# A change to a kernel

A Trainium2 kernel in raw Bass. Each change is traced through the code before it is run; then its result is given, and at the end why.

## The inputs

From the reference program:

~~~python
D_MODEL = 1024
BATCH = 1
SEQ = 512
DEPTH = 1
GRID_W = 64
CTX_LEN = 256
N_MIX_GROUPS = 4
D_GROUP = D_MODEL // N_MIX_GROUPS
D_MIX = N_MIX_GROUPS * D_GROUP
A_HEADS = 4
A_QK = 32
A_V = D_GROUP // A_HEADS
Q_BLOCK = 128
ROPE_BASE = 10000.0
B_HEADS = 4
B_DIM = D_GROUP // B_HEADS
WIN_R = 8
WIN_C = 16
POOL_SIZES = (2, 4, 8, 16)
POOL_CH = D_GROUP // len(POOL_SIZES)
HY_CH = D_GROUP
HY_ORDER = 2
HY_SHORT = 3
HY_BANDS = 16
HY_EMB = 1 + 2 * HY_BANDS
HY_HIDDEN = 64
HY_SIN_FREQ = 1.0
HY_MIN_DECAY = math.log(1e-2) / 1.5
HY_MAX_DECAY = math.log(1e-2) / 0.3
D_IN = 2 * A_HEADS * 2 * A_QK + A_HEADS * A_V + 3 * B_HEADS * B_DIM + D_GROUP + (HY_ORDER + 1) * HY_CH
N_EXPERTS = 16
N_EXPERT_GROUPS = 4
TOPK_GROUPS = 1
TOP_K = 2
D_EXPERT = 512
EPS = 1e-6
F32 = jnp.float32
DEPTH_2 = 2
N_META = 16
BLOCK = 128
META_PAD = BLOCK - N_META
RMS_EPS = 1e-6
NEG_INF = -1e30
LRU_WIDTH = D_MODEL // 2
LRU_HEADS = 8
LRU_BLOCK_W = LRU_WIDTH // LRU_HEADS
CONV_W = 4
LRU_C = 8.0
def setup_inputs(seed=0):
    out = dict(first_inputs(seed))
    for name, value in second_inputs(seed + 1).items():
        if name != "x":
            out[name + "_2"] = value
    return out
def setup_inputs(seed=0):
    import zlib
    import numpy as np
    out = dict(_drawn_inputs(seed))
    spreads = {}
    factors = {'a_lambda': 8.0,
     'b_rpb': 8.0,
     'mix_norm_ab_2': 3.708,
     'lru_b_a_2': 44.077,
     'lru_b_i_2': 32.54,
     'q_norm_2': 8.0,
     'k_norm_2': 8.0,
     'attn_sinks_2': 200.0,
     'mix_norm_ret_2': 75.863,
     'lru_conv_b_2': 4.927,
     'ffn_norm_2': 8.0}
    for name, (base, spread) in spreads.items():
        noise = np.random.default_rng([zlib.crc32(name.encode()), seed]).standard_normal(out[name].shape)
        drawn = base * np.exp(spread * noise) if base else spread * noise
        out[name] = jnp.asarray(drawn.astype(out[name].dtype))
    for name, factor in factors.items():
        out[name] = (out[name] * factor).astype(out[name].dtype)
    return out
~~~

## The kernel

This version passes the check below. Parts that the changes do not touch are left out, as marked.

~~~python
import math
from contextlib import ExitStack
import concourse.bass as bass
from concourse import mybir
ALU = mybir.AluOpType
ACT = mybir.ActivationFunctionType
AX_X = mybir.AxisListType.X
F32 = mybir.dt.float32
U32 = mybir.dt.uint32
I32 = mybir.dt.int32
P = 128
D = 1024
KT = D // P
S = 512
C = 256
META = 16
T2 = META + S
HALF2 = T2 // 2
NKEY = C + S
ST = S // P
NKT = NKEY // P
# ... lines 22 to 25 left out
EXPERTS = 16
# ... lines 27 to 39 left out
RING = 12
TILE = 1024
# ... lines 42 to 49 stand in the diff
    ("ret", 12 * RET_HEADS), ("ret_out", 16),
    ("ffn1", 2 * FFT + 24),
# ... lines 52 to 57 left out
START, N_TILES = {}, 0
for _name, _n in STREAM:
    START[_name] = N_TILES
# ... lines 61 to 73 left out
    at, out = 0, {}
# ... lines 75 to 79 left out
    def __init__(self, banks, order, after, released, order_step=0, free_step=0):
        self.bank, self.banks, self.order, self.after, self.released = banks[0], banks, order, after, released
        self.order_step, self.free_step = order_step, free_step
class Banks:
    def __init__(self):
        self.order = 0
# ... lines 86 to 88 left out
    def take(self, *banks):
        after = sorted({self.last[b] for b in banks if self.last[b] is not None})
        first = banks[0]
        self.releases[first] += 1
        p = Product(banks, self.order, after, self.releases[first])
        for b in banks:
            self.last[b] = (first, self.releases[first])
        self.order += 1
        return p
    def many(self, n, banks=tuple(range(8))):
        out = []
        for _ in range(n):
            out.append(self.take(banks[self.turn % len(banks)]))
            self.turn += 1
        return out
# ... lines 104 to 108 left out
        for bank in set(pattern):
# ... lines 110 to 140 left out
def plan():
# ... lines 142 to 144 left out
    r["f_h1"], r["f_h2"] = b.many(2, first_seven)
    r["f_h3"] = b.many(8, first_seven)
    r["x_sum"], r["ms_x"], r["f_sum"], r["f_norm"] = b.many(4, first_seven)
    r["f_spec"] = b.many(4, first_seven)
    r["mod1_rows"] = b.take(7)
# ... lines 150 to 172 stand in the diff
    def turned(s, kind):
        r["T", s, kind] = [b.take(5), b.take(6)]
    def weighed(s, kind):
        if s >= 0:
            r["PV", s, kind] = b.take(6)
    scores(0, "A")
    scores(0, "B")
    for s in range(len(STEPS)):
# ... lines 181 to 183 left out
        scores(s + 1, "B")
        turned(s, "B")
        if s % 2 == 1:
            r["out_1", s // 2] = b.take(7)
        weighed(s, "A")
# ... lines 189 to 206 stand in the diff
    r["before_jobs"] = b.settle()
    r["moe_out"] = b.many(8)
    r["ab_sum"], r["ms_ab"] = b.many(2)
# ... lines 210 to 262 left out
GROUPS = [(t, a) for t in range(5) for a in range(2)]
HALVES2 = [(0, HALF2), (HALF2, HALF2)]
QK_ORDER = [4, 0, 1, 2, 3]
# ... lines 266 to 283 left out
for _name, _n in (("ms_x", 1), ("ms_c", 1), ("ms_2", 1), ("ms_meta", 1), ("ms_ab", 1), ("ms_f", 1), ("qk_ms", 5),
                  (("ffn_ms", 0), 2), ("ms_ret", 2), (("ffn_ms", 1), 1)):
    _made += _n
# ... lines 287 to 298 stand in the diff
    c_off, c_n = offsets(CONST)
    f_off, f_n = offsets(FILTER)
    with ExitStack() as ctx:
        def sb(name, *shape):
            return ctx.enter_context(nc.sbuf_tensor(name, [P, *shape], F32))
        def sem(name):
            return ctx.enter_context(nc.semaphore(name))
        weights_and_work = sb("weights_and_work", RING * TILE + 23552)
        ring = weights_and_work[:, 0:RING * TILE].rearrange("p (r t) -> p r t", r=RING)
        arena = weights_and_work[:, RING * TILE:RING * TILE + 23552]
        x = sb("residual", KT, T2)
        h_flat = sb("normed", KT * NKEY)
# ... lines 311 to 315 left out
        ps = ctx.enter_context(nc.psum_tensor("products", [P, 8, 512], F32))
        h1 = h_flat[:, :].rearrange("p (k t) -> p k t", k=KT)
        h2 = h_flat[:, 0:KT * T2].rearrange("p (k t) -> p k t", k=KT)
        def par(name):
            o, n = s_off[name]
            return small[:, o:o + n]
# ... lines 322 to 324 left out
        def piece(of, at, *shape):
            n = math.prod(shape)
            v = of[:, at:at + n]
            if len(shape) == 2:
                v = v.rearrange("p (a b) -> p a b", a=shape[0])
            if len(shape) == 3:
                v = v.rearrange("p (a b c) -> p a b c", a=shape[0], b=shape[1])
            if len(shape) == 4:
                v = v.rearrange("p (a b c e) -> p a b c e", a=shape[0], b=shape[1], c=shape[2])
            return v
        con_flat = const[:, :]
        ident, ones, head_ones = con("ident"), con("ones"), con("head_ones")
# ... lines 337 to 339 left out
        silu_c = piece(tiny, 2, KT, 2)
        mod1 = piece(tiny, 18, 16, 2)
        gain1 = piece(tiny, 50, KT, 2)
        mod2 = tiny[:, 66:98]
# ... lines 344 to 365 left out
        ks = piece(arena, 2048, ST, 2, 256)
# ... lines 367 to 373 stand in the diff
        filt = piece(arena, 8192, ST, 2, 2, 256)
        diff = piece(arena, 12288, ST, 2, 256)
        arg = piece(arena, 14336, 3, S)
        sin1, sin2 = h_flat[:, 4736:5248], h_flat[:, 5248:5760]
        f_in = h_flat[:, 2048:2048 + f_n]
# ... lines 379 to 384 left out
        hy = piece(arena, 11276, 6, S)
        sig_t = piece(arena, 8192, 2, 2, 256)
        spec = piece(arena, 9216, 2, ST, 256)
        prod_t = piece(arena, 14348, 2, 2, 256)
# ... lines 389 to 395 stand in the diff
        pool_w = piece(arena, 17400, 2, P)
        aq = piece(arena, 0, 2, S)
        ak = piece(arena, 1024, 2, NKEY)
        bq = piece(arena, 2560, 2, S)
        bk = piece(arena, 3584, 2, NKEY)
        vals = piece(arena, 5120, NKT, 2, 256)
        o_tok = piece(arena, 8192, 2, 2, 256)
        prob_a = piece(arena, 9216, 2, NKEY)
        prob_b = arena[:, 10752:10752 + NKEY]
# ... lines 405 to 413 stand in the diff
        sq_a = piece(arena, 0, KT, T2)
        sq_2 = piece(arena, 17176, KT, S)
        mix_flat = mix[:, :, :].rearrange("p k t -> p (k t)")
        rows = piece(mix_flat, 0, ST, D)
        expert_w = [ring, piece(arena, 0, RING, TILE)]
# ... lines 419 to 439 left out
        zeros = h_flat[:, D:2 * D]
# ... lines 441 to 444 left out
        order, first, landing_e = (arena[:, a:a + EXPERTS] for a in (15640, 15656, 15672))
# ... lines 446 to 466 left out
        results = nc.dram_tensor("results", (2 * S + P, D), F32, kind="Internal").ap()
# ... lines 468 to 504 left out
        ret_t = [piece(mix_flat, 0, 4, HALF2), piece(h_flat, 4224, 4, HALF2), piece(mix_flat, 1056, 4, HALF2),
                 piece(mix_flat, 3168, 4, HALF2)]
        ret_sums = piece(arena, 14880, 2, 4, 512)
        part_r = [piece(arena, 22672, 3, HALF2), piece(h_flat, 5280, 3, HALF2)]
        out_t = [piece(arena, 8192 + 2048 * i, 8, S // 2) for i in range(3)]
# ... lines 510 to 517 stand in the diff
        act_step = sem("act_step")
        small_in, const_in, filter_in, x_in, ctx_in = (sem(n + "_in") for n in ("small", "const", "filter", "x", "ctx"))
        dft_in, att_in, swa_in, ret_in = (sem(n + "_in") for n in ("dft", "att", "swa", "ret"))
# ... lines 521 to 524 left out
        silu_ready = sem("silu_c_ready")
# ... lines 526 to 528 left out
        scaled = sem("h_scaled")
# ... lines 530 to 540 left out
        zero_set, results_zeroed, last_set = sem("zeros_set"), sem("results_zeroed"), sem("last_job_one_hot_set")
# ... lines 542 to 547 left out
        silu_out, hid_ready = sem("silu_ready"), sem("hidden_ready")
# ... lines 549 to 569 left out
        def bank(p, n=512):
            return ps[:, p.bank, 0:n]
# ... lines 572 to 579 left out
        def ready(eng, p, it=None):
            eng.wait_ge(done, plus(p.order + 1, p.order_step, it))
        def read(eng, p, it=None):
            eng.wait_ge(bank_free[p.bank], plus(p.released, p.free_step, it))
# ... lines 584 to 596 left out
        class Steps:
            def __init__(self, eng, step):
                self.eng, self.step, self.n, self.it, self.per = eng, step, 0, None, 0
            def link(self, ins):
                ins.then_inc(self.step, 1)
                self.n += 1
                self.eng.wait_ge(self.step, plus(self.n, self.per, self.it))
            def loop(self, it, per):
                self.it, self.per, self.first = it, per, self.n
            def end(self, turns):
                assert self.n - self.first == self.per, (self.n - self.first, self.per)
                self.n += self.per * (turns - 1)
# ... lines 609 to 626 stand in the diff
                    sp.wait_ge(sem_, value)
                sp.dma_start(ring[:, n % RING, :], d["weights"][n]).then_inc(landed[n % RING], 16)
            def stream(first, last):
                turns = (last - first) // RING
                if turns:
                    with sp.Fori(0, turns) as it:
                        for s in range(RING):
                            n = first + s
                            sem_, value = read_by(n - RING)
                            sp.wait_ge(sem_, it * RING + value)
                            sp.dma_start(ring[:, n % RING, :], d["weights"][it * RING + n]).then_inc(landed[n % RING], 16)
                for n in range(first + turns * RING, last):
                    load(n)
            before = START["ab_qk"]
            sp.dma_start(f_in[0:65, 0:FILTER_FIRST], d["filter"][0:65, 0:FILTER_FIRST]).then_inc(filter_in, 16)
            sp.wait_ge(small_in, 16)
            for n in range(RING):
                if n == 3:
                    sp.wait_ge(filter_rest_in, 16)
# ... lines 646 to 658 stand in the diff
                    sp.wait_ge(e_landed[slots[i]], 16)
                elif i < RING - 4:
                    sem_, value = read_by(before + i - RING)
# ... lines 662 to 681 left out
            with sp.Fori(2, EXPERTS) as it:
# ... lines 683 to 685 left out
                for i, s in enumerate(slots):
# ... lines 687 to 689 left out
                    sp.dma_start(weights_and_work[:, bass.ds(to + s * TILE, TILE)], d["experts"][e, i]).then_inc(e_landed[s], 16)
            sp.wait_ge(results_zeroed, 16 * 2 * ST)
            sp.wait_ge(y_stored, last * 16)
            for t in range(ST):
                for c in range(2):
                    at = (c * ST + t) * P
                    sp.dma_start(got[c][:, t, :], results[at:at + P, :]).then_inc(gathered[t], 16)
            sp.wait_ge(e_passed, n_jobs * EXPERT_TILES)
            for n in range(before, before + RING):
                sp.dma_start(ring[:, n % RING, :], d["weights"][n]).then_inc(landed[n % RING], 16)
# ... lines 700 to 702 left out
        def _(pool):
# ... lines 704 to 709 left out
            pool.dma_start(h1[:, :, 0:C], d["ctx"]).then_inc(ctx_in, 16)
            pool.dma_start(piece(arena, 4096, 4 * TILE), d["dft_half"]).then_inc(dft_in, 16)
            read(pool, r["f_spec"][-1])
            pool.wait_ge(conv_ready, 6)
# ... lines 714 to 733 stand in the diff
            def gather(job, before):
                pool.tensor_copy(gather_now, gather_i[:, job]).then_inc(passed, 1)
                waited(before)
                pool.indirect_dma_start(out=job_in, out_offset=None, in_=token_rows,
                                        in_offset=bass.IndirectOffsetOnAxis(ap=gather_now, axis=0)).then_inc(job_read, 16)
            def scatter(job, before):
                pool.tensor_copy(result_now, result_i[:, job]).then_inc(passed, 1)
                waited(before)
# ... lines 742 to 758 left out
            pool.wait_ge(results_zeroed, 16 * 2 * ST)
# ... lines 760 to 777 left out
            def v_weights(head):
                gain = par("norm_ret")
                for j in range(4):
                    n = START["ret"] + j
                    pool.wait_ge(landed[n % RING], 16 * (n // RING + 1 + head))
# ... lines 783 to 792 left out
        def _(pe):
            made = [0]
            tile_no = [0]
            def fill(p, it=None):
                for b, v in p.after:
                    pe.wait_ge(bank_free[b], plus(v, p.free_step, it))
            def finish(p, ins):
                assert p.order == made[0], (p.order, made[0])
                made[0] += 1
                ins.then_inc(done, 1)
            def weights(name, i, it=None):
                n = START[name] + i
                assert n == tile_no[0], (name, i, n, tile_no[0])
                tile_no[0] += 1
                pe.wait_ge(landed[n % RING], plus(16 * (n // RING + 1), 16, it))
                return ring[:, n % RING, :]
            def begin(ins):
                ins.then_inc(begun, 1)
            def linear(w, acts, products, pieces, before=None, it=None, tile_first=True):
                kt = w.shape[1]
                for j, (p, (at, n)) in enumerate(zip(products, pieces)):
                    fill(p, it)
                    for k in range(kt):
                        if before is not None and j == 0:
                            before(k)
                        m = pe.matmul(bank(p, n), w[:, k, :], acts[:, k, at:at + n], start=(k == 0), stop=(k == kt - 1))
                        if tile_first and j == 0 and k == 0:
                            begin(m)
                    finish(p, m)
            def k8(w):
                return w.rearrange("p (k m) -> p k m", k=KT)
# ... lines 824 to 837 left out
            def filters():
# ... lines 839 to 850 left out
                for i, p in enumerate(r["f_h3"]):
                    tt, half = i // 2, i % 2
# ... lines 853 to 876 left out
                w = dft_tile("dft_a")
# ... lines 878 to 880 left out
            def first_rows(first, last):
                p = r["mod1_rows"]
                if first == 0:
                    fill(p)
                    pe.wait_ge(silu_ready, 1)
                for i in range(first, last):
                    part, k = i % 2, i // 2
# ... lines 888 to 896 left out
            def group_sums(sq, p, n, base):
                fill(p)
                for k in range(KT):
                    pe.wait_ge(squares, base + k + 1)
                    o = 32 * (k % 4)
                    m = pe.matmul(ps[o:o + 32, p.bank, 0:n], ones[:, 0:32], sq[:, k, 0:n], start=(k < 4), stop=(k >= 4),
                                  skip_group_check=True)
                finish(p, m)
            def sum_groups(rows_, p, n, source):
# ... lines 906 to 911 stand in the diff
                for odd in range(2):
# ... lines 913 to 921 left out
            def modulation():
                w = dft_tile("dft_b")
# ... lines 924 to 927 left out
                for j in range(4):
                    m = pe.transpose(ps[:, p.bank, j * P:(j + 1) * P], mod_rows[:, j * P:(j + 1) * P], ident)
                finish(p, m)
# ... lines 931 to 940 stand in the diff
                            p = r["hy_t", o][2 * part + tt]
                            fill(p)
                            for c in range(2):
                                pe.wait_ge(folded, 4 * o + 2 * c + part + 1)
                                at = HALF * part + tt * P
                                m = pe.transpose(ps[:, p.bank, c * P:(c + 1) * P], fold[:, c, at:at + P], ident)
                            finish(p, m)
                def forward(o):
                    for kt in range(ST):
# ... lines 950 to 952 left out
                        for c in range(2):
                            part = (c + odd) % 2
# ... lines 955 to 976 left out
                sum_groups(c_rows, r["ms_c"], C, r["c_sum"])
# ... lines 978 to 986 left out
                inverse(1)
# ... lines 988 to 1008 stand in the diff
                    pe.wait_ge(att_in, 64)
                    pe.wait_ge(pooled, i + 1)
                    finish(p, pe.matmul(bank(p), pool_w[:, i, :], pool_y[:, i], start=True, stop=True))
# ... lines 1012 to 1018 left out
            def attentions():
                def scores(s, kind):
# ... lines 1021 to 1064 left out
                def out_1(s, i):
# ... lines 1066 to 1068 left out
                    if k == 0:
                        pe.wait_ge(landed[n % RING], 16 * (n // RING + 1))
# ... lines 1071 to 1096 left out
                for s in range(len(STEPS)):
# ... lines 1098 to 1102 left out
                    scores(s + 1, "B")
                    turn(s, "B")
                    out_1(s, 1)
                    weigh(s, "A")
# ... lines 1107 to 1125 stand in the diff
                for i in range(8):
                    if i % 2 == 0:
                        w = weights("w_out", i // 2).rearrange("p (m k c) -> p m k c", m=2, k=4)
                    p = r["w_out"][i]
                    fill(p)
                    for k in range(4):
                        m = pe.matmul(bank(p), w[:, i % 2, k], mix[:, k, 0:S], start=(k == 0), stop=(k == 3))
                        if i % 2 == 0 and k == 0:
# ... lines 1134 to 1142 stand in the diff
                    o = 32 * (k % 4)
                    pe.wait_ge(h_ready, 2 * KT + k + 1)
                    m = pe.matmul(ps[o:o + 32, p.bank, :], router_w[:, k, :], h2[:, k, 0:S], start=(k < 4), stop=(k >= 4),
                                  skip_group_check=True)
# ... lines 1147 to 1160 left out
                                  start=True, stop=True)
# ... lines 1162 to 1168 stand in the diff
                fill(p)
                pe.wait_ge(chosen, 1)
                pe.matmul(ps[:, p.bank, 0:(ST + 1) * EXPERTS], con("earlier"), picked.rearrange("p t e -> p (t e)"), start=True,
                          stop=False, skip_group_check=True)
# ... lines 1173 to 1187 left out
            def experts():
# ... lines 1189 to 1200 left out
                with pe.Fori(0, n_jobs) as it:
                    landing = pe.value_load(landing_i[0:1, bass.ds(it, 1)], min_val=16, max_val=16 * EXPERTS)
                    pe.wait_ge(job_turned, it * 2 + 2)
                    for side in range(2):
                        for pair in range(4):
                            s = slots[4 * side + pair]
                            pe.wait_ge(e_landed[s], landing)
                            for k in (2 * pair, 2 * pair + 1):
                                at = 512 * (k % 2)
                                for b in range(2):
                                    m = pe.matmul(ps[UNIT * b:UNIT * (b + 1), side, :], job_t[:, k, UNIT * b:UNIT * (b + 1)],
                                                  expert_w[b][:, s, at:at + 512], start=(k == 0), stop=(k == KT - 1),
                                                  skip_group_check=True)
# ... lines 1214 to 1216 left out
                    for half in range(2):
                        pe.wait_ge(hid_ready, it * 2 + half + 1)
# ... lines 1219 to 1221 left out
                    for k in range(4):
# ... lines 1223 to 1226 left out
                        for half in range(2):
                            for b in range(2):
                                m = pe.matmul(ps[UNIT * b:UNIT * (b + 1), 4 + half, :], hid_t[:, k, UNIT * b:UNIT * (b + 1)],
                                              expert_w[b][:, s, half * 512:(half + 1) * 512], start=(k == 0), stop=(k == 3),
                                              skip_group_check=True)
# ... lines 1232 to 1245 left out
                for k, p in enumerate(r["moe_out"]):
                    finish(p, pe.matmul(bank(p), job_out[:, k // 4, (k % 4) * P:(k % 4 + 1) * P], last_hot, start=False, stop=True,
                                        skip_group_check=True))
# ... lines 1249 to 1584 left out
        def _(act):
# ... lines 1586 to 1598 left out
            def copy(p, out, src, scale=1.0, it=None):
                ready(act, p, it)
                act.activation(out, src, ACT.Copy, scale=scale).then_inc(bank_free[p.bank], 1)
            def filters():
# ... lines 1603 to 1605 left out
                act.activation(silu_w[:, :, 0:2], par("c").rearrange("p (k v) -> p k v", k=KT), ACT.Silu).then_inc(silu_ready, 1)
# ... lines 1607 to 1637 left out
            def hyena():
# ... lines 1639 to 1642 left out
                def turned(o):
# ... lines 1644 to 1655 left out
                act.activation(rstd[:, T2:T2 + C], bank(p, C), ACT.Ln, bias=eps, scale=1.0 / 32).then_inc(bank_free[p.bank], 1)
                read(act, p)
                act.activation(rstd[:, T2:T2 + C], rstd[:, T2:T2 + C], ACT.Exp, scale=-0.5).then_inc(rstd_ready, 1)
# ... lines 1659 to 1661 left out
                for k in range(KT):
                    act.wait_ge(scaled, KT + k + 1)
                    act.activation(h1[:, k, 0:C], h1[:, k, 0:C], ACT.Identity, bias=mod1[:, k, 1:2]).then_inc(h_ready, 1)
            def projections():
# ... lines 1666 to 1671 stand in the diff
                for i in range(2):
                    copy(r["bq"][i], bq[:, i], bank(r["bq"][i]), DH ** -0.5)
                for i in range(2):
                    copy(r["bk"][2 * i], bk[:, i, C:], bank(r["bk"][2 * i]))
# ... lines 1676 to 1681 stand in the diff
                act.wait_ge(lam_arg, 1)
                act.activation(lam_t[:, 66:68], lam_t[:, 64:66], ACT.Exp).then_inc(lam_exp, 1)
                def exps(s, kind):
# ... lines 1685 to 1687 left out
                    act.wait_ge(max_a if kind == "A" else max_b, s + 1)
# ... lines 1689 to 1693 left out
                def turned(s, kind):
# ... lines 1695 to 1713 left out
                exps(0, "A")
# ... lines 1715 to 1717 left out
                    exps(s + 1, "A")
# ... lines 1719 to 1730 left out
            def router():
                squares_of(x[:, :, META:T2], sq_2, S, lambda k: read(act, r["w_out"][k]))
                root([r["ms_2"]], [(0, S)], rstd)
                for k in range(KT):
                    act.wait_ge(scaled, 2 * KT + k + 1)
                    act.activation(h2[:, k, 0:S], h2[:, k, 0:S], ACT.Identity, bias=mod2[:, 8 + k:9 + k]).then_inc(h_ready, 1)
# ... lines 1737 to 1742 left out
                act.activation(meta_sq, x[:, :, 0:META], ACT.Square, scale=D ** -0.5).then_inc(meta_squared, 1)
                act.wait_ge(gain_sq_set, 1)
                act.activation(gain_root, gain_sq, ACT.Ln, scale=1.0 / D).then_inc(gain_logs, 1)
# ... lines 1746 to 1748 left out
            def experts():
                act.wait_ge(jobs_ready, 1)
                n_jobs = act.value_load(n_jobs_i[0:1, 0:1], min_val=MIN_JOBS, max_val=MAX_JOBS)
                def turned(at, it):
# ... lines 1753 to 1979 left out
        def _(dve):
# ... lines 1981 to 1984 left out
            stt = dve.scalar_tensor_tensor
# ... lines 1986 to 1993 left out
            def norm(gain, src, dst, n, rs, sem_, root):
# ... lines 1995 to 2010 stand in the diff
                dve.memset(silu_w, 0.0)
# ... lines 2012 to 2015 left out
                dve.wait_ge(silu_ready, 1)
# ... lines 2017 to 2045 left out
                for k in range(KT):
                    tt_(h1[:, k, C:], x[:, k, META:T2], rstd[:, 0:S], ALU.mult).then_inc(scaled, 1)
            def mirrored(kt, c):
# ... lines 2049 to 2052 left out
                if c == 0:
                    stt(kc[:, kt], o, 0.5 / S, spec_e[:, kt, c], ALU.mult, ALU.add)
                    stt(kc[:, 2 + kt], o, -0.5 / S, spec_e[:, kt, c], ALU.mult, ALU.add).then_inc(bank_free[odd.bank], 1)
                else:
                    stt(ks[:, kt], o, 0.5 / S, spec_e[:, kt, c], ALU.mult, ALU.add)
                    stt(ks[:, 2 + kt], o, 0.5 / S, spec_e[:, kt, c], ALU.mult, ALU.subtract).then_inc(bank_free[odd.bank], 1)
            def modulation():
# ... lines 2060 to 2063 left out
                turned = ps[:, p.bank, :].rearrange("p (j g w) -> p g j w", j=4, g=4)[:, :, :, 0:2]
                add = bcast(par("ada_b")[:, 0:16].rearrange("p (g j) -> p g j", g=4), 3, 2)
                tt_(mod1.rearrange("p (g j) v -> p g j v", g=4), turned, add, ALU.add).then_inc(bank_free[p.bank], 1)
                read(dve, p)
                stt(gain1, mod1[:, 8:16], 1.0, bcast(par("norm1_g"), 2, 2), ALU.add, ALU.mult).then_inc(mod1_ready, 1)
                dve.wait_ge(mod1_ready, 1)
                for k in range(KT):
                    dve.wait_ge(scaled, k + 1)
                    ts(h1[:, k, C:], h1[:, k, C:], gain1[:, k, 0:1], mod1[:, k, 0:1], ALU.mult, ALU.add).then_inc(h_ready, 1)
                mirrored(1, 1)
                mirrored(1, 0)
            def hyena():
# ... lines 2076 to 2112 left out
                def gated(o):
                    for c, p in enumerate(r["hy_i", o]):
                        ready(dve, p)
                        stt(y_t, bank(p), conv_rs[:, 2 * o + c:2 * o + c + 1], skipped[:, c], ALU.mult, ALU.add).then_inc(bank_free[p.bank], 1)
# ... lines 2117 to 2134 left out
                dve.wait_ge(rstd_ready, ROOTS["ms_c"])
                for k in range(KT):
                    stt(h1[:, k, 0:C], h1[:, k, 0:C], gain1[:, k, 1:2], rstd[:, T2:T2 + C], ALU.mult, ALU.mult).then_inc(scaled, 1)
# ... lines 2138 to 2142 left out
            def projections():
# ... lines 2144 to 2180 left out
                al = par("a_lambda").rearrange("p (v c) -> p v c", v=4)
                link(tt_(lam_t[:, 0:64].rearrange("p (a c) -> p a c", a=2), al[:, 0:4:2], al[:, 1:4:2], ALU.mult))
# ... lines 2183 to 2188 stand in the diff
            def attentions():
# ... lines 2190 to 2203 left out
                def joined(s):
# ... lines 2205 to 2208 left out
                    stt(prob_a[:, 0], prob_a[:, 1], inv[:, 1:2], prob_a[:, 0], ALU.mult, ALU.add).then_inc(prob_ready, 1)
# ... lines 2210 to 2219 left out
                dve.memset(zeros, 0.0).then_inc(zero_set, 1)
# ... lines 2221 to 2223 left out
                maxima(0, "B")
# ... lines 2225 to 2231 stand in the diff
                        take_out(s // 2 - 1)
                    if s in OUT_AT:
                        head_norm(OUT_AT[s])
# ... lines 2235 to 2269 stand in the diff
                ts(gain_sq, gain_sq, EPS, None, ALU.add).then_inc(gain_sq_set, 1)
                tt_(gain_ab, par("final_g"), par("norm_ab"), ALU.mult)
                dve.memset(buffer_of[:, 0:EXPERTS // 2], 0.0)
                dve.memset(buffer_of[:, EXPERTS // 2:EXPERTS], float(RING * TILE))
                dve.memset(picked[:, ST], 0.0)
                dve.tensor_copy(router_w[:, :, 0:EXPERTS], par("router_w").rearrange("p (k e) -> p k e", k=KT))
# ... lines 2276 to 2282 stand in the diff
                shifted, e_, score, sel, gs, oh, tmp, selm, o1, o2 = (rt[j] for j in range(10))
# ... lines 2284 to 2324 left out
                link(tt_(col[10], col[8], col[9], ALU.add))
# ... lines 2326 to 2332 stand in the diff
                by_buffer = "p (h b) -> p b h"
# ... lines 2334 to 2361 left out
                for c in range(2):
                    half = slice(ST * c, ST * (c + 1))
                    tt_(slot_hot[:, half], bcast(lane, 1, ST), bcast(slot_of[:, half], 2, P), ALU.is_equal).then_inc(places, 1)
# ... lines 2365 to 2899 left out
    ones = np.ones((P, P))
# ... lines 2901 to 2920 left out
    on = (r < 16)[:, None]
# ... lines 2922 to 2957 left out
def lay_out(x, c, ctx, c_ctx, norm1_g, norm2_g, ada_w, ada_b, w_in, w_out, a_lambda, a_subln_g, b_rpb,
# ... lines 2959 to 2995 left out
    ada = ada0.reshape(KT, P, 6, TILE).transpose(2, 0, 1, 3).reshape(6 * KT, P, TILE)
    ada1 = alternate(ada[:KT], ada[KT:2 * KT])
    hy = tiles(w_in0[:, 1792:2560])
    mixers = np.concatenate([tiles(w_in0[:, a:a + 256]) for a in (0, 256, 768, 1024, 1536)])
    values = moving(np.concatenate([w_in0[:, 512:768], w_in0[:, 1280:1536]], 1))
# ... lines 3001 to 3008 left out
    ab_tiles = np.concatenate([tiles(ab[:, 0:1024]), tiles(ab[:, 1024:1536][:, q_cols]), tiles(ab[:, 1536:1664])])
    ab_v = tiles(ab[:, 1664:1792])
# ... lines 3011 to 3028 left out
                  tiles(ret[:, 1024 + h * 256:1280 + h * 256]), tiles(ret[:, 4096 + h * 512:4608 + h * 512])]
# ... lines 3030 to 3039 stand in the diff
        assert parts[name].shape == (n, P, TILE), (name, parts[name].shape)
    weights = np.concatenate([parts[name] for name, _ in STREAM], 0)
    small = {
        "c": np.stack([rows(np.asarray(c)[0]), rows(c_ctx)], 2), "norm1_g": rows(norm1_g), "norm2_g": rows(norm2_g),
# ... lines 3044 to 3094 left out
~~~

## The check

Each version is built for the chip and then run in the instruction-level simulator with its race detector on. The run must end, and the outputs must be finite and agree with the reference within bounds. A version can fail by a data race, a semaphore race, a deadlock, NaN or inf, wrong values, a read of memory that it has not written, or a refusal by the build. The simulator fills memory that was never written with NaN and refuses most reads of bytes that still belong to an earlier tile.

## Change 1, to the kernel above

~~~diff
--- before.py
+++ after.py
@@ -42,8 +42,7 @@
 STREAM = [
     ("mod1_a", 11), ("dft_a", 1),
     ("mod1_b", 5), ("dft_b", 1),
-    ("hyena", 6), ("mixers", 10), ("values", 4),
-    ("mod2", 36),
+    *((name, n) for i in range(16) for name, n in ((f"first_{i}", 1), (f"mod2_{i}", 2))), ("values", 4), ("out_1", 4),
     ("w_out", 4),
     ("ab_qk", 5), ("ab_values", 1), ("ab_x", 4), ("lru_gates", 1), ("ab_gate", 4), ("ab_out", 8),
     ("ffn0", 2 * FFT + 24),
@@ -150,23 +149,29 @@
     r["f_spec"] += b.many(2, first_seven)
     r["mod1"], = b.many(1, first_seven)
     r["f_spec"] += b.many(2, first_seven)
-    r["hy"] = b.many(3)
-    r["c_sum"], = b.many(1)
-    r["hy_t", 0] = b.many(4)
-    r["hy"] += b.many(1)
-    r["ms_c"], = b.many(1)
-    r["hy_f", 0] = b.many(4)
-    r["hy"] += b.many(1)
-    r["hy_i", 0] = b.many(2)
-    r["hy"] += b.many(1)
-    r["hy_t", 1] = b.many(4)
-    r["aq"] = b.many(1)
-    r["hy_f", 1] = b.many(4)
-    r["aq"] += b.many(1)
-    r["hy_i", 1] = b.many(2)
-    for name, n in (("ak", 4), ("rope", 4), ("bq", 2), ("bk", 4), ("pool", 2), ("v", NKT),
-                    ("pool_w", 2)):
-        r[name] = b.many(n)
+    first_six = tuple(range(6))
+    def six(n):
+        return b.many(n, first_six)
+    r["hy"] = six(3)
+    r["c_sum"], = six(1)
+    r["hy_t", 0] = six(4)
+    r["hy"] += six(1)
+    r["ms_c"], = six(1)
+    r["hy_f", 0] = six(4)
+    r["hy"] += six(1)
+    r["hy_i", 0] = six(2)
+    r["hy"] += six(1)
+    r["hy_t", 1] = six(4)
+    r["aq"] = six(1)
+    r["hy_f", 1] = six(4)
+    r["aq"] += six(1)
+    r["mod2_rows"] = [b.take(7)]
+    r["hy_i", 1] = six(2)
+    for name, n in (("ak", 4), ("rope", 4), ("bq", 2), ("bk", 4), ("pool", 2)):
+        r[name] = six(n)
+    r["mod2_rows"].append(b.take(6))
+    r["v"] = six(NKT)
+    r["mod2"], r["pool_w"] = six(2), six(2)
     def scores(s, kind):
         if s < len(STEPS):
             r["scores", s, kind] = b.take(0, 1, 2) if kind == "A" else b.take(3, 4)
@@ -189,18 +194,14 @@
         if s in OUT_AT:
             r["OT", OUT_AT[s]] = [b.take(5), b.take(6)]
     weighed(len(STEPS) - 1, "B")
-    r["mod2"] = [b.take(0)]
     r["OT", ST - 1] = [b.take(5), b.take(6)]
     b.turn = 1
     r["w_out"] = b.many(8)
-    r["mod2"] += b.many(1)
     r["ms_2"], = b.many(1)
-    r["mod2"] += b.many(1)
     r["router"], = b.many(1)
     r["rows"] = b.many(1)
     r["logits"], = b.many(1)
     r["rows"] += b.many(7)
-    r["mod2"] += b.many(1)
     r["rank"], = b.many(1)
     r["slots"], = b.many(1)
     r["ms_meta"], = b.many(1)
@@ -287,12 +288,8 @@
     ROOTS[_name] = _made
 MIXED_1 = 2
 MIXED_2 = MIXED_1 + 4
-def mod2_tile(j):
-    return 2 * (j % 2) + j // 16, j // 2 % 8
-def mod2_at(j):
-    return START["mod2"] + j + j // 8 + 1
 def out_1_at(m):
-    return START["mod2"] + 9 * (m // 2)
+    return START["out_1"] + m // 2
 def two_blocks(nc, d):
     r = plan()
     s_off, s_n = offsets(SMALL)
@@ -367,7 +364,8 @@
         dft_in_t = piece(arena, 4096, 2, 2, S)
         dft_out_t = piece(arena, 6144, 2, ST, HALF)
         spec_e = piece(arena, 17656, 2, 2, 2, 256)
-        silu_w = piece(arena, 19704, KT, 32)
+        silu_w = piece(arena, 16912, KT, 32)
+        mod2_rows = piece(arena, 8192, 2, S)
         mod_rows = arena[:, 19960:19960 + S]
         sq_c = piece(arena, 20480, KT, C)
         sq_x = piece(arena, 0, KT, S)
@@ -389,7 +387,7 @@
         y_t = piece(arena, 16396, S)
         fold = piece(arena, 15372, 2, S)
         skipped = hy[:, 0:2]
-        half_skip = piece(arena, 16908, 2, 2)
+        half_skip = piece(arena, 17168, 2, 2)
         bias = piece(arena, 17656, HEADS, 15, GRID)
         rope_a = piece(arena, 21496, 2, S)
         pool_inv = piece(arena, 22520, 2, S)
@@ -405,9 +403,6 @@
         prob_t = piece(arena, 12288, 2, NKT, P)
         raw_a = piece(mix[:, :, :].rearrange("p k t -> p (k t)"), 0, 4, S)
         o_sq = arena[:, 13824:13824 + 256]
-        part_out = [arena[:, a:a + S] for a in [14080 + S * m for m in range(6)] + [21496, 21496 + S]]
-        acc2 = piece(h_flat, 2 * D, 4, TILE)
-        mod_term = h_flat[:, 0:D]
         pool_u = piece(arena, 9216, 2, S + 16)
         pool_s = [piece(arena, 10272 + 1056 * i, 2, S + 16) for i in range(4)]
         pool_y = piece(arena, 9216 + 1056 * 5, 2, S)
@@ -510,8 +505,6 @@
         out_sums = [piece(arena, 14880, 4, TILE), piece(mix_flat, 0, 4, TILE)]
         landed = [sem(f"weights_in_{i}") for i in range(RING)]
         begun = sem("tile_begun")
-        mod_read = sem("modulation_tiles_read")
-        mod_scaled, mod_added = sem("pool_modulation_scaled"), sem("pool_modulation_added")
         done = sem("products_done")
         bank_free = [sem(f"bank_free_{i}") for i in range(8)]
         dve_step = sem("dve_step")
@@ -609,18 +602,13 @@
                 self.it, self.per = None, 0
         @block.sync
         def _(sp):
-            first_end = START["hyena"]
-            mod2, mod2_end = START["mod2"], START["mod2"] + 36
+            first_end, out_1 = START["first_0"], START["out_1"]
             def read_by(t):
-                if t < mod2:
+                if t < out_1:
                     return begun, t + 2
-                if t < mod2_end:
-                    part, j = (t - mod2) // 9, (t - mod2) % 9 - 1
-                    if j < 0:
-                        return done, r["out_1", 2 * part + 1].order + 1
-                    j += 8 * part
-                    return (mod_added, j // 2 + 1) if j % 2 else (mod_read, j // 2 + 1)
-                return begun, t - 36 + 3
+                if t < out_1 + 4:
+                    return done, r["out_1", 2 * (t - out_1) + 1].order + 1
+                return begun, t - 4 + 3
             def load(n):
                 if n >= RING:
                     sem_, value = read_by(n - RING)
@@ -646,13 +634,10 @@
                 load(n)
             for n in range(RING, first_end + RING):
                 load(n)
-            stream(first_end + RING, mod2 + RING)
-            for n in range(mod2 + RING, before):
-                load(n)
-                if n == mod2 + RING + 9:
-                    sp.wait_ge(zero_set, 1)
-                    for i in range(2 * ST):
-                        sp.dma_start(results[i * P:(i + 1) * P, :], zeros).then_inc(results_zeroed, 16)
+            stream(first_end + RING, before)
+            sp.wait_ge(zero_set, 1)
+            for i in range(2 * ST):
+                sp.dma_start(results[i * P:(i + 1) * P, :], zeros).then_inc(results_zeroed, 16)
             slots = [(before + i) % RING for i in range(EXPERT_TILES)]
             def first_of(e, i):
                 if e:
@@ -714,20 +699,6 @@
             pool.wait_ge(scaled, 2 * KT)
             for to, name in ((bias, "bias"), (rope_a, "rope_a"), (pool_inv, "pool_inv"), (pool_w, "pool_w")):
                 pool.dma_start(to, d[name]).then_inc(att_in, 16)
-            pool.wait_ge(silu_ready, 1)
-            ready(pool, r["scores", 0, "A"])
-            for j in range(1, 32, 2):
-                n = mod2_at(j)
-                part, k = mod2_tile(j)
-                w = ring[:, n % RING, :]
-                pool.wait_ge(landed[n % RING], 16 * (n // RING + 1))
-                if k == 0:
-                    pool.tensor_scalar(acc2[:, part], w, silu_c[:, k, 0:1], None, ALU.mult).then_inc(mod_added, 1)
-                else:
-                    pool.tensor_scalar(mod_term, w, silu_c[:, k, 0:1], None, ALU.mult).then_inc(mod_scaled, 1)
-                    pool.wait_ge(mod_scaled, j // 2 - part + 2)
-                    pool.tensor_tensor(acc2[:, part], acc2[:, part], mod_term, ALU.add).then_inc(mod_added, 1)
-                pool.wait_ge(mod_added, j // 2 + 1)
             def waited(before):
                 pool.wait_ge(passed, before)
                 pool.tensor_tensor(pool_turn, ones[:, 0:1], ones[:, 0:1], ALU.mult).then_inc(passed, 1)
@@ -906,6 +877,22 @@
                 fill(p)
                 read(pe, source)
                 finish(p, pe.matmul(bank(p, n), ones, rows_, start=True, stop=True))
+            def first_tile(i):
+                return k8(weights(f"first_{i}", 0))
+            def second_rows(i):
+                p, k = r["mod2_rows"][i // KT], i % KT
+                if k == 0:
+                    fill(p)
+                for part in range(2):
+                    w = weights(f"mod2_{i}", part)
+                    for half in range(2):
+                        o = 32 * (2 * part + half)
+                        m = pe.matmul(ps[o:o + 32, p.bank, :], silu_w[:, k, :], w[:, 512 * half:512 * (half + 1)], start=(k == 0),
+                                      stop=(k == KT - 1), skip_group_check=True)
+                        if half == 0:
+                            begin(m)
+                if k == KT - 1:
+                    finish(p, m)
             def dft_tile(name):
                 return weights(name, 0).rearrange("p (c t k) -> p c t k", c=2, t=ST)
             def spectra(kt, c, w):
@@ -931,10 +918,12 @@
                 spectra(1, 0, w)
             def hyena():
                 def tile(i):
-                    linear(k8(weights("hyena", i)), h1, [r["hy"][i]], [(C, S)],
+                    linear(first_tile(i), h1, [r["hy"][i]], [(C, S)],
                            before=(lambda k: pe.wait_ge(h_ready, k + 1)) if i == 0 else None)
+                    second_rows(i)
                 def query(i):
-                    linear(k8(weights("mixers", i)), h1, [r["aq"][i]], [(C, S)])
+                    linear(first_tile(6 + i), h1, [r["aq"][i]], [(C, S)])
+                    second_rows(6 + i)
                 def turned(o):
                     for part in range(2):
                         for tt in range(2):
@@ -988,21 +977,31 @@
             def projections():
                 pe.wait_ge(h_ready, 2 * KT)
                 for i in range(2):
-                    linear(k8(weights("mixers", 2 + i)), h1, r["ak"][2 * i:2 * i + 2], [(C, S), (0, C)])
+                    linear(first_tile(8 + i), h1, r["ak"][2 * i:2 * i + 2], [(C, S), (0, C)])
+                    second_rows(8 + i)
                 for i in range(4):
                     p = r["rope"][i]
                     fill(p)
                     read(pe, r["aq"][i] if i < 2 else r["ak"][2 * (i - 2)])
                     finish(p, pe.matmul(bank(p), con("swap_a"), raw_a[:, i], start=True, stop=True))
                 for i in range(2):
-                    linear(k8(weights("mixers", 4 + i)), h1, [r["bq"][i]], [(C, S)])
+                    linear(first_tile(10 + i), h1, [r["bq"][i]], [(C, S)])
+                    second_rows(10 + i)
                 for i in range(2):
-                    linear(k8(weights("mixers", 6 + i)), h1, r["bk"][2 * i:2 * i + 2], [(C, S), (0, C)])
+                    linear(first_tile(12 + i), h1, r["bk"][2 * i:2 * i + 2], [(C, S), (0, C)])
+                    second_rows(12 + i)
                 for i in range(2):
-                    linear(k8(weights("mixers", 8 + i)), h1, [r["pool"][i]], [(C, S)])
+                    linear(first_tile(14 + i), h1, [r["pool"][i]], [(C, S)])
+                    second_rows(14 + i)
                 w = [weights("values", j).rearrange("p (k n) -> p k n", k=2) for j in range(4)]
                 for t in range(NKT):
                     token_major(r["v"][t], lambda k, t=t: h1[:, k, t * P:(t + 1) * P], w, P, t == NKT - 1)
+                for i, p in enumerate(r["mod2"]):
+                    fill(p)
+                    read(pe, r["mod2_rows"][i])
+                    for j in range(4):
+                        m = pe.transpose(ps[:, p.bank, j * P:(j + 1) * P], mod2_rows[:, i, j * P:(j + 1) * P], ident)
+                    finish(p, m)
                 for i in range(2):
                     p = r["pool_w"][i]
                     fill(p)
@@ -1107,19 +1106,8 @@
                     if s in OUT_AT:
                         feature_major(OUT_AT[s])
                 weigh(len(STEPS) - 1, "B")
-                modulation_2(0, (0,))
-                tile_no[0] += 36
+                tile_no[0] += 4
                 feature_major(ST - 1)
-            def modulation_2(j, parts):
-                p = r["mod2"][j]
-                fill(p)
-                pe.wait_ge(mod_read, 16)
-                pe.wait_ge(mod_added, 16)
-                for n, part in enumerate(parts):
-                    for i in range(8):
-                        m = pe.matmul(ps[:, p.bank, 8 * n + i:8 * n + i + 1], acc2[:, part, i * P:(i + 1) * P], ones[:, 0:1],
-                                      start=True, stop=True)
-                finish(p, m)
             def first_out():
                 for p in r["OT", ST - 1]:
                     read(pe, p)
@@ -1134,9 +1122,7 @@
                             begin(m)
                     finish(p, m)
             def router():
-                modulation_2(1, (2,))
                 summed_square(sq_2, [r["ms_2"]], [(0, S)], 1)
-                modulation_2(2, (1,))
                 p = r["router"]
                 fill(p)
                 for k in range(KT):
@@ -1162,7 +1148,6 @@
                 finish(p, m)
                 for i in range(1, 2 * ST):
                     turn_rows(i)
-                modulation_2(3, (3,))
                 ranks()
             def ranks():
                 p = r["rank"]
@@ -1666,6 +1651,7 @@
                 for i in range(2):
                     copy(r["aq"][i], raw_a[:, i], bank(r["aq"][i]), 32 ** -0.5)
                 act.wait_ge(mixed, 2)
+                copy(r["mod2_rows"][0], mod2_rows[:, 0], bank(r["mod2_rows"][0]))
                 for i in range(2):
                     copy(r["ak"][2 * i], raw_a[:, 2 + i], bank(r["ak"][2 * i]))
                     copy(r["ak"][2 * i + 1], ak[:, i, 0:C], bank(r["ak"][2 * i + 1], C))
@@ -1676,6 +1662,7 @@
                     copy(r["bk"][2 * i + 1], bk[:, i, 0:C], bank(r["bk"][2 * i + 1], C))
                 for i in range(2):
                     copy(r["pool"][i], pool_u[:, i, 8:8 + S], bank(r["pool"][i]))
+                copy(r["mod2_rows"][1], mod2_rows[:, 1], bank(r["mod2_rows"][1]))
                 for t in range(NKT):
                     copy(r["v"][t], vals[:, t], bank(r["v"][t]).rearrange("p (a c) -> p a c", a=2))
             def attentions():
@@ -1995,16 +1982,6 @@
                 dve.wait_ge(rstd_ready, ROOTS[root])
                 for k in range(KT):
                     stt(dst[:, k, 0:n], src[:, k, 0:n], gain[:, k:k + 1], rs, ALU.mult, ALU.mult).then_inc(sem_, 1)
-            def mod2_term(j):
-                n = mod2_at(j)
-                part, k = mod2_tile(j)
-                w, acc = ring[:, n % RING, :], acc2[:, part]
-                dve.wait_ge(landed[n % RING], 16 * (n // RING + 1))
-                if k == 0:
-                    ts(acc, w, silu_c[:, k, 0:1], None, ALU.mult).then_inc(mod_read, 1)
-                else:
-                    dve.wait_ge(mod_read, j // 2)
-                    stt(acc, w, silu_c[:, k, 0:1], acc, ALU.mult, ALU.add).then_inc(mod_read, 1)
             def filters():
                 dve.memset(eps, EPS)
                 dve.memset(eps_squared, EPS * EPS)
@@ -2183,6 +2160,12 @@
                 dve.tensor_reduce(lam_t[:, 64:66], lam_t[:, 0:64].rearrange("p (a c) -> p a c", a=2), AX_X, ALU.add)\
                     .then_inc(lam_arg, 1)
                 link(ts(sub_g, par("subln_g"), 1.0 - LAM_INIT, None, ALU.mult))
+                for i, p in enumerate(r["mod2"]):
+                    ready(dve, p)
+                    turned = ps[:, p.bank, :].rearrange("p (j g w) -> p g j w", j=4, g=4)[:, :, :, 0:1]
+                    add = par("ada_b")[:, 16 + 16 * i:32 + 16 * i].rearrange("p (g j) -> p g j", g=4).unsqueeze(3)
+                    tt_(mod2[:, 16 * i:16 * i + 16].rearrange("p (g j) -> p g j", g=4).unsqueeze(3), turned, add, ALU.add)\
+                        .then_inc(bank_free[p.bank], 1)
                 for i, p in enumerate(r["pool_w"]):
                     ready(dve, p)
                     ts(mix[:, 4 + i, 0:S], bank(p), par("pool_scale")[:, i:i + 1], None, ALU.mult).then_inc(bank_free[p.bank], 1)
@@ -2225,7 +2208,9 @@
                 def take_out(m):
                     p = r["out_1", m]
                     ready(dve, p)
-                    dve.tensor_copy(part_out[m], bank(p)).then_inc(bank_free[p.bank], 1)
+                    read(dve, r["mod2"][0])
+                    xm = x[:, m, META:T2]
+                    stt(xm, bank(p), mod2[:, m:m + 1], xm, ALU.mult, ALU.add).then_inc(bank_free[p.bank], 1)
                 for s in range(len(STEPS)):
                     joined(s)
                     if s % 2 == 0 and s > 0:
@@ -2235,35 +2220,23 @@
                     maxima(s + 1, "A")
                     if s % HEADS == 0 and s > 0:
                         head_squares(s // HEADS - 1)
-                    mod2_term(2 * s)
                     read(dve, r["scores", s, "B"])
                     dve.reciprocal(row_inv[:, s % 2, 2:3], row_sum[:, s % 2, 2:3]).then_inc(inv_b, 1)
                     maxima(s + 1, "B")
                 take_out(7)
                 head_squares(ST - 1)
                 head_norm(ST - 1)
-            def modulation_2(j, parts):
-                p = r["mod2"][j]
-                ready(dve, p)
-                for n, part in enumerate(parts):
-                    ins = tt_(mod2[:, 8 * part:8 * part + 8], ps[:, p.bank, 8 * n:8 * n + 8],
-                              par("ada_b")[:, 16 + 8 * part:24 + 8 * part], ALU.add)
-                ins.then_inc(bank_free[p.bank], 1)
-                read(dve, p)
             def first_out():
-                modulation_2(0, (0,))
+                read(dve, r["out_1", 7])
                 for i, p in enumerate(r["w_out"]):
                     xi = x[:, i, META:T2]
-                    if i == 0:
-                        read(dve, r["out_1", 7])
-                    link(stt(xi, part_out[i], mod2[:, i:i + 1], xi, ALU.mult, ALU.add))
                     ready(dve, p)
                     stt(xi, bank(p), mod2[:, i:i + 1], xi, ALU.mult, ALU.add).then_inc(bank_free[p.bank], 1)
                     if i > 0:
                         add_square(sq_2, i - 1, 2 * KT, S)
                 add_square(sq_2, KT - 1, 2 * KT, S)
             def router():
-                modulation_2(1, (2,))
+                read(dve, r["mod2"][1])
                 link(stt(gain2, mod2[:, 16:24], 1.0, par("norm2_g"), ALU.add, ALU.mult))
                 link(dve.memset(router_w, 0.0))
                 link(tt_(gain_sq, par("final_g"), par("final_g"), ALU.mult))
@@ -2276,7 +2249,7 @@
                 link(tt_(part_sum, ident[:, 0:EXPERTS], ident[:, 32:32 + EXPERTS], ALU.add))
                 for o in (64, 96):
                     link(tt_(part_sum, part_sum, ident[:, o:o + EXPERTS], ALU.add))
-                modulation_2(2, (1,))
+                dve.wait_ge(results_zeroed, 16 * 2 * ST)
                 norm(gain2, x[:, :, META:T2], h2, S, rstd[:, 0:S], scaled, "ms_2")
                 p = r["logits"]
                 ready(dve, p)
@@ -2326,7 +2299,6 @@
                 link(dve.reciprocal(col[11], col[10]))
                 for c in range(2):
                     link(tt_(gate_c[:, c], col[8 + c], col[11], ALU.mult))
-                modulation_2(3, (3,))
                 p = r["rank"]
                 ready(dve, p)
                 count, end = (rt[16][:, j] for j in range(2))
@@ -3030,10 +3002,13 @@
     ro = np.asarray(ret_w_out_2)[0]
     ro = tiles(ro).reshape(KT, P, 2, TILE).transpose(0, 2, 1, 3).reshape(16, P, TILE)
     out_2, out_1 = (tiles(w_out0)[:, :, a:a + 512].reshape(4, 2, P, 512).transpose(0, 2, 1, 3).reshape(4, P, TILE) for a in (0, 512))
-    mod2 = np.stack([ada[16 + 8 * mod2_tile(j)[0] + mod2_tile(j)[1]] for j in range(32)]).reshape(4, 8, P, TILE)
-    mod2 = np.concatenate([out_1[:, None], mod2], 1).reshape(36, P, TILE)
-    parts = {"mod1_a": ada1[:11], "dft_a": k["dft"][:1], "mod1_b": ada1[11:], "dft_b": k["dft"][1:], "hyena": hy[[4, 5, 0, 1, 2, 3]], "mixers": mixers, "values": values,
-             "mod2": mod2, "w_out": out_2, "ab_qk": ab_tiles[[8 + i for i in QK_ORDER]], "ab_values": ab_v,
+    first_tiles = np.concatenate([hy[[4, 5, 0, 1, 2, 3]], mixers])
+    interleaved = {}
+    for i in range(16):
+        at = 16 * (i // KT) + 16 + i % KT
+        interleaved[f"first_{i}"], interleaved[f"mod2_{i}"] = first_tiles[i:i + 1], ada[[at, at + KT]]
+    parts = {"mod1_a": ada1[:11], "dft_a": k["dft"][:1], "mod1_b": ada1[11:], "dft_b": k["dft"][1:], **interleaved, "values": values,
+             "out_1": out_1, "w_out": out_2, "ab_qk": ab_tiles[[8 + i for i in QK_ORDER]], "ab_values": ab_v,
              "ab_x": ab_tiles[0:4], "lru_gates": gates, "ab_gate": ab_tiles[4:8], "ab_out": ab_o, "ffn0": ffn[0], "ret": np.concatenate(heads), "ret_out": ro,
              "ffn1": ffn[1]}
     for name, n in STREAM:
~~~

### Trace

1. The diff in order.
   - STREAM interleaves `first_i` (1 tile) and `mod2_i` (2 tiles), then has `values` and `out_1`.
   - `plan()` confines the mixer products to banks 0 to 5. `mod2_rows` takes banks 7 and 6, and `mod2` becomes two products before `pool_w`.
   - `out_1_at` changes. `silu_w` moves to 16912, `half_skip` to 17168, and `mod2_rows` is new at 8192.
   - `part_out`, `acc2`, `mod_term` and three semaphores go.
   - Sync: `read_by`, one `stream`, zeroing after it.
   - Pool loses its modulation loop. PE gains `second_rows` and two transposed products and loses `modulation_2`. ACT gains two copies.
   - DVE computes `mod2` in projections, writes `x` in `take_out`, and waits for `results_zeroed` in the router.
   - The host packs the tiles.

2. Tile numbers. 11+1+5+1 gives first_0 = 18. Then 48 tiles cover 18..65, values 66..69, out_1 70..73, w_out 74..77, ab_qk 78. Before: 18+6+10+4 = 38, plus 36 = 74 for w_out. Every later START is unchanged, so ring slots and landed counts after that point stand.

3. Does `stream(first_end + RING, before)` wait by one linear law? It is stream(30, 78): 48 tiles, exactly 4 turns. The tiles waited for are t = 18..65, all below out_1 = 70, so `begun, t + 2` holds for every trip: first t=18 needs 20, last t=65 needs 67. `second_rows` calls `begin(m)` once per part, at half 0, and `linear` once per tile, so one begin per tile in order. The value 67 comes from values tile 66. No wait cycle appears.

4. Expert loads call `read_by(before + i - RING)` for i < 8, t = 66..73. Tiles 66..69 use begun up to 71. The old rule for the last values tile was also t+2 with an extra begin, which `t - 36 + 3` shows; the new `t - 4 + 3` keeps the same allowance, and no removed PE line held a begin. Tiles 70..73 wait for product 2q+1 of their pair, matching `out_1_at(m) = START + m // 2`. `tile_no[0] += 4` lands on 74.

5. Product order. Query(1) uses first_7, so `second_rows(7)` finishes `mod2_rows[0]` right after aq[1] and before hy_i 1, as planned. `second_rows(15)` finishes `mod2_rows[1]` after pool[1] and before v. PE then issues mod2 and pool_w. The assertion on `made[0]` holds on these lines.

6. Is bank 7 or 6 taken by another product while rows accumulate? Bank 7 last held `mod1_rows`, whose release is the fill at i=0; `six` never touches it. Bank 6 held only first-seven products, and the fill at i=8 waits for the last. The four outputs start at partitions 0, 32, 64, 96. The Trainium skill's PSUM page makes the zero region one bank by written quadrants, so the four start=True groups do not clear each other.

7. Can six banks instead of eight deadlock? Numbering from hy0 = 0 without mod2_rows: aq0 = 22, f1 = 23..26, aq1 = 27, i1 = 28, 29. The fill of 28 now waits for aq0's release, formerly for a t1 product. ACT releases aq0 in `projections`, after its context loop waiting `scaled` up to 16. If DVE scaled the context only after `gated(1)`, this would be a cycle. The DVE call order is partly left out. Yet ACT has `act.wait_ge(mixed, 2)` after the aq copies, which would be redundant if the mixing preceded the scaling; five hidden DVE lines follow the scaling loop. The printed lines point to scaling first. The other distances (rope 34 on 28, bk 40 on 34, v 46 on 40) wait only for earlier work.

8. Space. `silu_w` is 256 floats, 16912..17168; y_t ends at 16908; `half_skip` ends at 17172; sq_2 begins at 17176, pool_w at 17400 and bias at 17656. silu_w must live until i=15, and the bias DMA no longer covers it. In the filter phase the visible arg ends at 15872. Some neighbouring definitions are left out.

9. `mod2_rows` 8192..9216 overlays sig_t and o_tok. PE's forward(1) reads of sig_t precede the matmul whose `done` lets ACT copy row 0. o_tok is filled from PV products, which PE issues after the mod2 transposes. vals ends at 8192 and pool_u begins at 9216. No overlap is live.

10. Layout. Chunk `at = 16*(i//8)+16+i%8` gives parts 0 and 1 for i < 8, and 2 and 3 after. Group g = 2·part+half, and column j·128+p becomes index 8·part+4·half+j, which is `(g j)`. Slice 0:1 selects c. ada_b[16+16i : 32+16i] matches. The operands are one PSUM and one SBUF tensor, legal on DVE. All 128 rows are written because M is 32.

11. `take_out` waits `ready` on the product and `read(dve, r["mod2"][0])` before using the gate. `first_out` reads out_1 7's release before updating x, and earlier take_outs finished before it in DVE FIFO order. The dropped `link` stood between successive `add_square` calls. Was it needed? In the old code add_square(6) and add_square(7) already followed each other directly, and 7 followed its stt without a link, so the helper carries its own wait. ACT's squares wait for each w_out release.

12. Zeroing: memset, `zero_set`, eight DMAs, then DVE waits 128 before `norm` writes h2 over zeros. The pool and sync waits for the same value remain. Sync waits for zero_set only after issuing tile 77, so attention has all its weights.

13. The removed pool waits guarded only its removed reads of `silu_c` and `acc2`; the later printed pool work starts with `passed` and `results_zeroed`. Router gain2 reads mod2 after `read(dve, r["mod2"][1])`. ACT's bias use follows `scaled`.

14. Weighing. No printed line yields a fault. The riskiest new access is the fill of hy_i 1 behind aq0's release, closed by the placement of `mixed` after the aq copies. Next is silu_w's new home, closed by the visible extents. The forecast is a pass, with remaining doubt on the left-out lines.

Verdict before the run: it passes the check (chance of passing: 82 in 100).

### Result

The version passed the check. It also gave the right result on a Trainium2 chip.

## Why change 1 passed

A near version failed with a data race:

~~~text
RaceCondition: Single-core race (core 0)
WRITE(normed) without proper synchronization with prior op READ(normed) that updates results_zeroed to 128, but this WRITE only waited on results_zeroed >= 0. The prior op is SDMA packets on HWDGE queue of SP (qSPDynamicHW) engines 0,1,2,3,4,5,6,7,8,9,10,11,12,13,14,15 (#86 on engine 0).
Prior Instruction I-236 :  SP DMACopy out=[dt.float32@results_set+917504:[[1024, 128], [1, 1024]]] in=[dt.float32@normed_set+1024:[[6144, 128], [1, 1024]]] queue=qSPDynamicHW mode=Copy oob_is_err=True cce_op=AluOpType.bypass single_packet=False ant_dge_precooked=True  update:S[results_zeroed]+=16
[cut]
~~~

From that version to this one:

~~~diff
--- before.py
+++ after.py
@@ -2250,4 +2250,5 @@
                 for o in (64, 96):
                     link(tt_(part_sum, part_sum, ident[:, o:o + EXPERTS], ALU.add))
+                dve.wait_ge(results_zeroed, 16 * 2 * ST)
                 norm(gain2, x[:, :, META:T2], h2, S, rstd[:, 0:S], scaled, "ms_2")
                 p = r["logits"]
~~~

`zeros` is `h_flat[:, D:2 * D]`, floats 1024 to 2047 of `normed`. The router's `norm` writes `h2` at 528 per k, so k = 1, 2 and 3 fall on those floats. SP reads them in eight DMAs to `results`, and the read is over only when `results_zeroed` reaches 16 * 2 * 4 = 128. The line that keeps this right is `dve.wait_ge(results_zeroed, 16 * 2 * ST)`, directly before `norm`.

The near version lacks only that line. Its message names the last zeroing copy, I-236: output offset 917504 = 896 * 1024, input at offset 1024 of `normed_set`. A write then waited only for `results_zeroed >= 0`. The message as cut names no writer; likely it is the `norm`.

In the kernel before, the copies came before later weight loads, and DVE waited for such loads in `mod2_term`; its last tile, 72, is loaded after tile 59, where the zeroing stood. The DMA page says that a semaphore increment lands after every earlier write of its SDMA engine, so those waits likely ordered the zeroing too. This change removes them and puts the zeroing behind tile 77.

The rule that decides comes from the message and the DMA page: where, as here, no later DMA of SP's queue is waited for, a reader DMA on that queue is known finished only at its full semaphore count.

The trace in hindsight. The forecast was right. Step 12 decided it: memset, `zero_set`, eight DMAs, then the wait for 128 before `norm` writes over `zeros`. Step 14 did not rank it, and named the fill of `hy_i` 1 as riskiest instead; no step said what had ordered the zeroing before. Step 13 is too narrow where it says that the removed pool waits guarded only reads of `silu_c` and `acc2`: they also guarded the reads of landed ring tiles and the writes of `acc2` and `mod_term` over `h_flat`. Those accesses went as well, so nothing turned on it. Steps 7 (scaling before mixing), 8 (unseen neighbours of `silu_w`), and 11 (the wait inside `add_square`) rested on left-out lines, and step 4 assumed the extra begin. The pass, in the simulator and on the chip, settles these doubts for the run: no deadlock from six banks, and no clash at `silu_w`'s new place.

To carry over. When a change moves a DMA behind later loads on its queue, or removes an engine's waits on those loads, find the next write over the DMA's source and check that its engine waits for that DMA's full count.
